# A change to a kernel

A Trainium2 kernel in raw Bass. Each change is traced through the code before it is run; then its result is given, and at the end why.

## The inputs

From the reference program:

~~~python
D_MODEL = 2048
BATCH = 1
SEQ = 512
DEPTH = 1
CHUNK = 64
MIX_WIDTH = D_MODEL
SSM_WIDTH = MIX_WIDTH // 2
POOL_WIDTH = MIX_WIDTH - SSM_WIDTH
SSM_GROUP = 16
SSM_GROUPS = SSM_WIDTH // SSM_GROUP
SSM_STATE = 64
POOL_WINDOWS = (2, 4, 8, 16)
POOL_GROUPS = len(POOL_WINDOWS)
POOL_GROUP = POOL_WIDTH // POOL_GROUPS
D_FF = ((8 * D_MODEL // 3 + 255) // 256) * 256
EPS = 1e-6
DT_MIN = 1e-3
DT_MAX = 1e-1
kernel_name = "hybrid_s5_multiscale_pool_block"
_drawn_inputs = setup_inputs
def setup_inputs(seed: int = 0) -> dict:
    key = jax.random.key(seed)
    ks = jax.random.split(key, 24)
    f32 = jnp.float32
    nrm = lambda k, shape, s: jax.random.normal(k, shape, f32) * s
    gain = lambda k, shape: 1.0 + 0.02 * jax.random.normal(k, shape, f32)
    G, P, H = SSM_GROUPS, SSM_STATE, SSM_GROUP
    lam_im0 = jnp.pi * jnp.arange(P, dtype=f32)
    return {
        "x": jax.random.normal(ks[0], (BATCH, SEQ, D_MODEL), f32),
        "norm_mix": gain(ks[1], (DEPTH, D_MODEL)),
        "w_in": nrm(ks[2], (DEPTH, D_MODEL, MIX_WIDTH), D_MODEL ** -0.5),
        "lambda_re": -0.5 + 0.01 * jax.random.normal(ks[3], (DEPTH, G, P), f32),
        "lambda_im": lam_im0 + 0.01 * jax.random.normal(ks[4], (DEPTH, G, P), f32),
        "log_step": jax.random.uniform(ks[5], (DEPTH, G), f32, math.log(DT_MIN), math.log(DT_MAX)),
        "b_re": nrm(ks[6], (DEPTH, G, P, H), (2.0 * H) ** -0.5),
        "b_im": nrm(ks[7], (DEPTH, G, P, H), (2.0 * H) ** -0.5),
        "c_re": nrm(ks[8], (DEPTH, G, H, P), (2.0 * P) ** -0.5),
        "c_im": nrm(ks[9], (DEPTH, G, H, P), (2.0 * P) ** -0.5),
        "d_skip": nrm(ks[10], (DEPTH, G, H), 1.0),
        "w_glu": nrm(ks[11], (DEPTH, SSM_WIDTH, SSM_WIDTH), SSM_WIDTH ** -0.5),
        "b_glu": nrm(ks[12], (DEPTH, SSM_WIDTH), 0.01),
        "w_pool": nrm(ks[13], (DEPTH, POOL_GROUPS, POOL_GROUP, POOL_GROUP), POOL_GROUP ** -0.5),
        "b_pool": nrm(ks[14], (DEPTH, POOL_GROUPS, POOL_GROUP), 0.01),
        "pool_scale": gain(ks[15], (DEPTH, POOL_WIDTH)),
        "w_out": nrm(ks[16], (DEPTH, MIX_WIDTH, D_MODEL), MIX_WIDTH ** -0.5),
        "norm_ffn": gain(ks[17], (DEPTH, D_MODEL)),
        "w_gate": nrm(ks[18], (DEPTH, D_MODEL, D_FF), D_MODEL ** -0.5),
        "w_up": nrm(ks[19], (DEPTH, D_MODEL, D_FF), D_MODEL ** -0.5),
        "w_down": nrm(ks[20], (DEPTH, D_FF, D_MODEL), D_FF ** -0.5),
        "norm_final": gain(ks[21], (D_MODEL,)),
    }
def setup_inputs(seed=0):
    import zlib
    import numpy as np
    out = dict(_drawn_inputs(seed))
    spreads = {}
    factors = {'norm_mix': 4.434,
     'lambda_re': 64.0,
     'lambda_im': 31.0,
     'log_step': 31.904,
     'b_re': 43.608,
     'b_im': 44.04,
     'c_re': 43.84,
     'c_im': 43.552,
     'b_glu': 186.409,
     'b_pool': 8.0,
     'pool_scale': 5.025,
     'norm_ffn': 12.511,
     'norm_final': 21.157}
    for name, (base, spread) in spreads.items():
        noise = np.random.default_rng([zlib.crc32(name.encode()), seed]).standard_normal(out[name].shape)
        drawn = base * np.exp(spread * noise) if base else spread * noise
        out[name] = __import__('jax').numpy.asarray(drawn.astype(out[name].dtype))
    for name, factor in factors.items():
        out[name] = (out[name] * factor).astype(out[name].dtype)
    return out
~~~

## The kernel

This version passes the check below. Parts that the changes do not touch are left out, as marked.

~~~python
import math
from contextlib import ExitStack
import concourse.bass as bass
from concourse import mybir
D_MODEL = 2048
SEQ = 512
SSM_WIDTH = 1024
GROUPS, STATE, GCH = 64, 64, 16
WINDOWS = (2, 4, 8, 16)
POOL_GROUP = 256
D_FF = ((8 * D_MODEL // 3 + 255) // 256) * 256
EPS = 1e-6
P = 128
KT = D_MODEL // P
NW = 512
CH = 8
NC = SEQ // CH
ROUNDS = 4
FG = D_FF // NW
RAW_SLOTS = 3
SPLIT_SLOTS = 3
LATE_SLOTS = 8 - SPLIT_SLOTS
def emit(nc, x, norm_mix, w_in, lambda_re, lambda_im, log_step, b_re, b_im, c_re, c_im, d_skip,
         w_glu, b_glu, w_pool, b_pool, pool_scale, w_out, norm_ffn, w_gate, w_up, w_down,
         norm_final, out):
    f32, f32r, i32 = mybir.dt.float32, mybir.dt.float32r, mybir.dt.int32
    ALU, ACT, AX = mybir.AluOpType, mybir.ActivationFunctionType, mybir.AxisListType
    mult, add, sub = ALU.mult, ALU.add, ALU.subtract
    base = (nc.sbuf_base + 63) // 64 * 64
    end = nc.sbuf_usable_end
    def at(name, shape, dt, offset):
        size = 4
        for n in shape[1:]:
            size *= n
        assert offset + size <= end, (name, offset, size, end)
        return nc.alloc_sbuf_tensor_at(name, shape, dt, offset=offset)
    KB = 1024
    R_H = base
    R_A = R_H + 64 * KB
    R_W = R_A + 32 * KB
    R_S = R_W + RAW_SLOTS * 4 * KB + SPLIT_SLOTS * 8 * KB
    H_hi = at("H_hi", [P, KT, SEQ], f32r, R_H)
    H_lo = at("H_lo", [P, KT, SEQ], f32r, R_H + 32 * KB)
    x_tok = at("x_tok", [P, 4, D_MODEL], f32, R_A)
    UG = at("UG", [P, 8, CH, NC], f32, R_A)
    V = at("V", [P, 8, CH, NC], f32, R_A + 16 * KB)
    res_tok = at("res_tok", [P, 4, D_MODEL], f32, R_A)
    raw = [at(f"raw{i}", [P, 2, NW], f32, R_W + 4 * KB * i) for i in range(RAW_SLOTS)]
    R_W2 = R_W + RAW_SLOTS * 4 * KB
    w_hi = [at(f"w_hi{i}", [P, 2, NW], f32r, R_W2 + 8 * KB * i) for i in range(SPLIT_SLOTS)]
    w_lo = [at(f"w_lo{i}", [P, 2, NW], f32r, R_W2 + 8 * KB * i + 4 * KB) for i in range(SPLIT_SLOTS)]
    top = [R_S]
    def take(name, shape, dt=f32, part=P):
        size = 4
        for n in shape:
            size *= n
        t = at(name, [part, *shape], dt, top[0])
        top[0] += (size + 31) // 32 * 32
        return t
    ident = take("ident", [P])
    ones = take("ones", [P])
    vecs = take("vecs", [P])
    rstd = take("rstd", [SEQ])
    ssq = take("ssq", [4, 4])
    rtok = take("rtok", [4])
    vtok = take("vtok", [4])
# ... lines 67 to 81 stand in the diff
    QR = [take(f"q{k}", [8, CH, GCH]) for k in ("re", "im")]
    zr = take("zr", [8, NC])
# ... lines 84 to 91 stand in the diff
    s_re = take("s_re", [8, NC + 1])
    s_im = take("s_im", [8, NC + 1])
    yt = at("yt", [64, CH, 2, P], f32, R_QT)
    tmp1024 = at("tmp1024", [P, 8, CH, GCH], f32, R_Q + 8 * KB)
    c_raw = [at(f"c_raw{k}", [P, 8, STATE], f32, R_Q + 2 * KB * k) for k in range(2)]
    b_raw = [at(f"b_raw{k}", [P, 4, 8, GCH], f32, R_QT + 2 * KB * k) for k in range(2)]
    t512 = [at(f"t512_{k}", [P, 32, GCH], f32, R_Q + 4 * KB + 2 * KB * k) for k in range(2)]
    pw = [at(f"pw{k}", [P, 4, 32], f32, R_Q + 4 * KB + 512 * k) for k in range(2)]
    pt = [at(f"pt{k}", [P, 32, 32], f32, R_A + 16 * KB + 4 * KB * k) for k in range(2)]
# ... lines 101 to 106 stand in the diff
    M_lo = at("M_lo", [P, 8, SEQ], f32r, R_T + 16 * KB)
    gsig = at("gsig", [P, 4, SEQ], f32, R_T + 32 * KB)
    pmix = at("pmix", [P, 4, SEQ], f32, R_T + 40 * KB)
    pl = [take(f"pl{k}", [CH, NC]) for k in range(2)]
    pl_s = take("pl_s", [2, CH])
    dpl = [at(f"dpl{k}", [P, CH, NC], f32, R_Q + 8 * KB + 2 * KB * k) for k in range(2)]
    dpl_s = at("dpl_s", [P, 2, CH], f32, R_Q + 12 * KB)
    F_hi = at("F_hi", [P, 4, SEQ], f32r, R_T)
    F_lo = at("F_lo", [P, 4, SEQ], f32r, R_T + 8 * KB)
    gate = at("gate", [P, 4, SEQ], f32, R_T + 16 * KB)
    fsq = at("fsq", [P, NW], f32, R_H)
# ... lines 118 to 125 stand in the diff
        def sem(name):
            return ctx.enter_context(nc.semaphore(name))
        free = [sem("half0_free"), sem("half1_free")]
        x_loaded = [sem(f"x_loaded{i}") for i in range(4)]
        raw_full = [sem(f"raw_full{i}") for i in range(RAW_SLOTS)]
        hi_done = sem("w_hi_done")
# ... lines 132 to 143 left out
        consts = sem("consts_ready")
        x_hi = sem("x_hi")
        x_lo = sem("x_lo")
        x_sq = sem("x_squares")
        trig_in = sem("trig_in")
        trig = sem("trig")
        chain = sem("dve_chain")
        gp_chain = sem("gp_chain")
        var_rdy = sem("mean_square_ready")
# ... lines 153 to 160 stand in the diff
        pooled = sem("pooled")
        pool_rdy = sem("pooled_split")
        g_rdy = sem("g_split")
        ms_rdy = sem("mixed_ssm_split")
        mp_rdy = sem("mixed_pool_split")
        silu_done = sem("silu_done")
# ... lines 167 to 174 left out
        jobs = {}
        uses = [0, 0]
        def job(name, half):
            jobs[name] = (half, uses[half], uses[half] + 1)
# ... lines 179 to 182 left out
        assert PER % RAW_SLOTS == 0 and PER % SPLIT_SLOTS == 0
        IN_COLS = (0, 1, 3, 2)
        after = {0: [("xt", 1)], 1: [("vec", 0)], 2: [("xt", 2)], 3: [("xt", 3)], 4: [("ct", 0)],
                 5: [("rms", 0)]}
        for r in range(ROUNDS):
# ... lines 188 to 191 left out
        for s, p in enumerate((P_OUT + 8, P_OUT + 16, P_OUT + 28, P_GATE)):
# ... lines 193 to 206 left out
        for number, (name, s, pairs) in enumerate(products):
# ... lines 208 to 214 left out
        aux_count = {name: n + 1 for n, name in enumerate(aux_order)}
        loop_uses = tuple(uses)
        G = jobs["gate"][0]
        LOOP = {"gate": (G, 0), "down0": (1 - G, 0), "down1": (G, 1), "down2": (1 - G, 1),
                "down3": (G, 2), "up": (1 - G, 2)}
        assert jobs["up"][0] == 1 - G
        LAST_HALF = (G, 1 - G, G, 1 - G)
        def split_slot(n):
            m = n - P_LAST
            if 0 <= m < LATE_SLOTS:
                return late[m]
            slot = (m - LATE_SLOTS if m >= 0 else n) % SPLIT_SLOTS
            return w_hi[slot], w_lo[slot]
        def slot_used(n):
            m = n - P_LAST
            if n < SPLIT_SLOTS or 0 <= m < LATE_SLOTS:
                return None
            return n - SPLIT_SLOTS + 1 - (LATE_SLOTS if m >= 0 else 0)
# ... lines 233 to 235 left out
        def wait_half(eng, name):
            half, need, _ = jobs[name]
            if need:
                eng.wait_ge(free[half], need)
            return half
        def wait_emptied(eng, name):
            half, _, then = jobs[name]
            eng.wait_ge(free[half], then)
        def wait_aux(eng, name):
            eng.wait_ge(aux_done, aux_count[name])
        def loop_free(name, i, after):
            half, nth = LOOP[name]
            return free[half], i * 3 + (loop_uses[half] + nth + after)
        def pair_src(w, rows, cols):
            return w[0, rows:rows + 2 * P, cols].rearrange("(k p) n -> p k n", p=P)
        def static_src(n):
            def cols(s):
                return slice(s * NW, (s + 1) * NW)
# ... lines 254 to 260 left out
                return w_pool[0, 2 * m:2 * m + 2, :, :].rearrange("g (k p) d -> p g k d", p=P)
            if n < P_GATE:
                s, _, m = out_pair(n)
                return pair_src(w_out, 256 * m, cols(s))
            if n < P_UP:
                return pair_src(w_gate, 256 * (n - P_GATE), cols(0))
# ... lines 267 to 272 stand in the diff
            s, a, o = 2 ** level, level_sums(sums, k, level), level_sums(sums, k, level + 1)
            if s < CH:
                step(engine.tensor_tensor(o[:, s:, :], a[:, s:, :], a[:, :CH - s, :], add))
                step(engine.tensor_tensor(o[:, 0:s, 1:], a[:, 0:s, 1:], a[:, CH - s:, :NC - 1], add))
                step(engine.tensor_copy(o[:, 0:s, 0:1], a[:, 0:s, 0:1]))
            else:
                step(engine.tensor_tensor(o[:, :, 1:], a[:, :, 1:], a[:, :, :NC - 1], add))
                step(engine.tensor_copy(o[:, :, 0:1], a[:, :, 0:1]))
            settle()
        def window_mean(engine, step, settle, sums, head, k):
            w, v, cur = WINDOWS[k // 2], V[:, k, :, :], level_sums(sums, k, levels(k))
            nj, ncol = min(w, CH), max(1, w // CH)
            for c in range(ncol):
                step(engine.tensor_tensor(head[:, c, 0:nj], cur[:, 0:nj, c], inv_n[:, c, 0:nj], mult))
            settle()
            for c in range(ncol):
                step(engine.tensor_tensor(head[:, c, 0:nj], head[:, c, 0:nj], v[:, 0:nj, c], sub))
            if engine is nc.vector:
                settle()
                step(engine.scalar_tensor_tensor(out=v, in0=cur, scalar=1.0 / w, in1=v,
                                                 op0=mult, op1=sub))
            else:
                step(engine.tensor_scalar(cur, cur, 1.0 / w, None, mult))
                settle()
                step(engine.tensor_tensor(v, cur, v, sub))
            settle()
            for c in range(ncol):
                ins = engine.tensor_copy(v[:, 0:nj, c], head[:, c, 0:nj])
                if c < ncol - 1:
                    step(ins)
# ... lines 303 to 305 left out
        def _(sp):
            def load(n, src, done=None):
                if n >= RAW_SLOTS:
                    sp.wait_ge(lo_done, n - RAW_SLOTS + 1 if done is None else done)
# ... lines 310 to 312 left out
                sp.dma_start(dst, src).then_inc(raw_full[n % RAW_SLOTS], 16)
            def load_x(s):
                for j in range(2):
                    sp.dma_start(x_tok[64 * j:64 * j + 64, :, NW * s:NW * s + NW],
                                 x[0].rearrange("(c t j) n -> j c t n", t=4, j=2)
                                 [j, :, :, NW * s:NW * s + NW]).then_inc(x_loaded[s], 16)
            def rows(v):
                return v.rearrange("o (r p) -> (o r) p", p=P)
            def load_vectors():
                for q in range(2):
                    sp.dma_start(lstep[64 * q:64 * q + 64, :, :],
                                  log_step[0].rearrange("(b q g) -> q b g", q=2, g=8)[q]
                                  .partition_broadcast(64)).then_inc(step_loaded, 16)
                for k, lam in enumerate((lambda_re, lambda_im)):
                    for b in range(4):
                        r0 = 64 + 32 * k + 8 * b
                        sp.dma_start(vec_rows[r0:r0 + 8, :].rearrange("g (q p) -> g q p", q=2),
                                      lam[0, 16 * b:16 * b + 16, :]
                                      .rearrange("(q g) p -> g q p", q=2)).then_inc(rows_loaded, 16)
                for src, r0, n in ((rows(norm_mix), 0, 16), (rows(norm_ffn), 16, 16),
                                   (rows(b_glu), 32, 8),
                                   (b_pool.rearrange("o k (r p) -> (o k r) p", p=P), 40, 8),
                                   (rows(pool_scale), 48, 8),
                                   (d_skip.rearrange("o (r g) h -> (o r) (g h)", g=8), 56, 8)):
                    sp.dma_start(vec_rows[r0:r0 + n, :], src).then_inc(rows_loaded, 16)
            def load_c():
                for k, cm in enumerate((c_re, c_im)):
                    sp.dma_start(c_raw[k][:, :, :],
                                  cm[0].rearrange("(b g) h p -> (g h) b p", g=8)).then_inc(c_loaded, 16)
            def load_b(q):
                for k, bm in enumerate((b_re, b_im)):
                    for b in range(4):
                        sp.dma_start(b_raw[k][64 * q:64 * q + 64, b, :, :],
# ... lines 346 to 352 left out
            def store_u(r):
                wait_emptied(sp, f"in{r // 2}")
                sp.dma_start(u_dram[2 * r:2 * r + 2].rearrange("b p k c -> p b k c"),
                             UG[:, 2 * r:2 * r + 2, :, :]).then_inc(u_stored, 16)
            def load_u8(r):
                sp.wait_ge(u_stored, 32 * (r // 2 + 1))
                if r:
                    wait_aux(sp, f"e{r - 1}")
                for d in range(CH):
# ... lines 362 to 369 stand in the diff
                    load_c()
                if n in (4, 5):
                    load_b(n - 4)
                for r in store_at.get(n, ()):
# ... lines 374 to 379 stand in the diff
                        sp.wait_ge(pool_rdy, 8)
                    load_x(n - (P_OUT + 6))
            with nc.sync.Fori(0, FG - 1) as i:
                for m in range(PER):
                    if m < 8:
                        src = w_gate[0, 256 * m:256 * m + 256, bass.ds(i * NW + NW, NW)]
                    elif m < 16:
# ... lines 387 to 392 left out
            for m in range(8):
                c, kp = divmod(m, 2)
                load(P_LAST + m, pair_src(w_down, (FG - 1) * NW + 256 * kp, slice(c * NW, (c + 1) * NW)))
            sp.dma_start(gfin[:, :], norm_final.partition_broadcast(P)).then_inc(gf_loaded, 16)
            for t in range(4):
                for part in range(2):
                    cs = slice(2 * NW * part, 2 * NW * (part + 1))
                    sp.wait_ge(o_rdy, 2 * t + part + 1)
                    for j in range(2):
                        sp.dma_start(out[0, 2 * t + j:SEQ:CH, cs], res_tok[64 * j:64 * j + 64, t, cs]) \
                            .then_inc(out_stored, 16)
            sp.wait_ge(out_stored, 16 * 16)
        @block.scalar
        def _(act):
            def round_hi(n, full=None, used=None):
# ... lines 408 to 411 left out
                nc.scalar.copy(split_slot(n)[0][:, :, :], raw[n % RAW_SLOTS][:, :, :]).then_inc(hi_done, 1)
            def h_tiles(kind, s):
                wait_aux(act, f"{kind}{s}")
                half = jobs[f"{kind}{s}"][0]
                for b in range(4):
                    k, tile = h_tile(kind, s, b)
                    nc.scalar.activation(H_hi[:, tile, :], ps[:, half, b, :], ACT.Copy,
                                         scale=vecs[:, k:k + 1]).then_inc(x_hi, 1)
            def square(t, rows_=x_tok, before=0):
                if before + t:
                    act.wait_ge(x_sq, before + t)
                nc.scalar.activation(sq_junk[:, :], rows_[:, t, :], ACT.Square,
                                     accum_out=ssq[:, t, 0:1]).then_inc(x_sq, 1)
# ... lines 425 to 442 left out
            nc.scalar.activation(par[:, 8, :], par[:, 6, :], ACT.Sin).then_inc(trig, 1)
            nc.scalar.activation(par[:, 9, :], par[:, 7, :], ACT.Sin).then_inc(trig, 1)
# ... lines 445 to 448 left out
            def small(kind, r):
                half = jobs[key(kind, r)][0]
                if kind == "a":
                    wait_aux(act, f"a{r}")
                    for b in range(4):
                        last = nc.scalar.copy(
# ... lines 455 to 460 stand in the diff
                    if r:
                        act.wait_ge(s_rdy, r)
                    for k, st in enumerate((s_re, s_im)):
                        last = nc.scalar.copy(st[:, :, 1:],
                                              ps[:, half, k, :].rearrange("p (g c) -> p g c", g=8))
                    last.then_inc(free[half], 1)
                elif kind == "i":
                    wait_aux(act, f"i{r}")
                    for b in range(4):
                        last = nc.scalar.copy(
                            yt[:, :, b // 2, 64 * (b % 2):64 * (b % 2) + 64]
                            .rearrange("c j (g h) -> c g j h", h=GCH),
                            ps[0:64, half, b, :].rearrange("c (g j h) -> c g j h", g=4, h=GCH))
                    last.then_inc(free[half], 1)
                elif kind == "y":
                    wait_aux(act, f"y{r}")
                    for q in range(2):
                        last = nc.scalar.activation(
                            UG[:, 2 * r + q, :, :], ps[:, half, q, :].rearrange("p (j c) -> p j c", j=CH),
                            ACT.Gelu)
                    last.then_inc(free[half], 1)
                elif kind == "rt":
                    h_tiles("rt", r)
            for n in range(6, P_LOOP):
# ... lines 485 to 488 left out
                for s in range(2):
                    if behind == P_GLU + 4 * s + 3:
                        act.wait_ge(w_used, behind + 1)
                        half = jobs[f"gl{s}"][0]
                        if s:
                            act.wait_ge(ms_rdy, 4)
                        for b in range(4):
                            last = nc.scalar.activation(gsig[:, b, :], ps[:, half, b, :], ACT.Sigmoid,
                                                        bias=vecs[:, 32 + 4 * s + b:33 + 4 * s + b])
                        last.then_inc(free[half], 1)
# ... lines 499 to 525 left out
                        act.wait_ge(fin_sq, m)
                    nc.scalar.activation(fsq[:, :], res_tok[:, t, NW * c:NW * c + NW], ACT.Square,
                                         accum_out=ssq[:, t, c:c + 1]).then_inc(fin_sq, 1)
                act.wait_ge(var_rdy, 3 + t)
                nc.scalar.activation(stok[:, t:t + 1], vtok[:, t:t + 1], ACT.Sqrt).then_inc(root_done, 1)
        @block.gpsimd
# ... lines 532 to 552 stand in the diff
                nc.gpsimd.tensor_tensor(lo[:, :, :], raw[n % RAW_SLOTS][:, :, :],
                                        hi[:, :, :].bitcast(f32), sub).then_inc(lo_done, 1)
            steps = [0]
            def step(ins):
                steps[0] += 1
                ins.then_inc(gp_chain, 1)
            def settle():
                gp.wait_ge(gp_chain, steps[0])
            pieces = [(k, level) for k in range(4, 8) for level in range(levels(k) + 1)]
# ... lines 562 to 567 stand in the diff
                    wait_emptied(gp, "in2")
                for k, level in pieces[:2]:
                    pieces.pop(0)
                    if level < levels(k):
                        shifted_add(nc.gpsimd, step, settle, pl, k, level)
                    else:
                        window_mean(nc.gpsimd, step, settle, pl, pl_s, k).then_inc(pooled, 1)
                        gp.wait_ge(pooled, k - 3)
# ... lines 576 to 582 left out
        def _(dve):
            steps = [0]
            def step(ins):
                steps[0] += 1
                ins.then_inc(chain, 1)
            def settle():
                dve.wait_ge(chain, steps[0])
            def tt(o, a, b, op):
                step(nc.vector.tensor_tensor(o, a, b, op))
            def ts(o, a, s1, s2, op0, op1=None):
                if op1 is None:
                    step(nc.vector.tensor_scalar(o, a, s1, None, op0))
                else:
                    step(nc.vector.tensor_scalar(o, a, s1, s2, op0, op1))
            def stt(o, a, s, b, op0, op1):
                step(nc.vector.scalar_tensor_tensor(out=o, in0=a, scalar=s, in1=b, op0=op0, op1=op1))
            def inverse_root(y, var, root, nth):
                dve.wait_ge(root_done, nth)
                step(nc.vector.reciprocal(y, root))
# ... lines 602 to 611 left out
            half = jobs["gains"][0]
            nc.vector.tensor_copy(vecs[:, 0:KT], ps[:, half, 0, 0:KT]).then_inc(free[half], 1)
            wait_emptied(dve, "gains")
            def h_tiles(kind, s):
                wait_aux(dve, f"{kind}{s}")
                half = jobs[f"{kind}{s}"][0]
                for b in range(4):
                    k, tile = h_tile(kind, s, b)
                    dve.wait_ge(x_hi, k + 1)
                    last = nc.vector.scalar_tensor_tensor(
                        out=H_lo[:, tile, :], in0=ps[:, half, b, :], scalar=vecs[:, k:k + 1],
# ... lines 623 to 625 left out
                last.then_inc(free[half], 1)
# ... lines 627 to 631 left out
            def mean_square(nth):
                dve.wait_ge(x_sq, 4 * nth)
                nc.vector.tensor_scalar(vtok[:, :], ssq[:, :, 0], 1.0 / D_MODEL, EPS, mult, add) \
                    .then_inc(var_rdy, 1)
            def take_rstd(name):
                wait_aux(dve, name)
                half = jobs[name][0]
                nc.vector.tensor_copy(rstd[:, :], ps[:, half, 0, :]).then_inc(free[half], 1)
                wait_emptied(dve, name)
            h_tiles("xt", 0)
            h_tiles("xt", 1)
            wait_aux(dve, "vec")
            half = jobs["vec"][0]
# ... lines 645 to 651 stand in the diff
            def exp_parts(src, two_n, f, em1):
                ts(f, src, -88.0, 88.0, ALU.max, ALU.min)
                settle()
                ts(two_n, f, LOG2E, MAGIC, mult, add)
                settle()
                ts(two_n, two_n, MAGIC, None, sub)
# ... lines 658 to 666 left out
                ts(pari[:, :], two_n, 127.0, 2.0 ** 23, add, mult)
                settle()
                step(nc.vector.tensor_copy(two_n, pari[:, :].bitcast(f32)))
# ... lines 670 to 690 left out
            settle()
            ts(v_[7], v_[6], -1.0, None, mult)
            settle()
            tt(v_[7], v_[7], v_[6], ALU.min)
            settle()
            nc.vector.tensor_scalar(v_[7], v_[7], math.pi / 2, None, add).then_inc(trig_in, 1)
# ... lines 697 to 703 stand in the diff
            half = jobs["ct"][0]
            step(nc.vector.tensor_copy(ct_re[:, :, :, :].rearrange("p b g h -> p (b g h)"),
                                       ps[:, half, 0, :]))
            nc.vector.tensor_scalar(ct_in[:, :, :, :].rearrange("p b g h -> p (b g h)"),
                                    ps[:, half, 1, :], -1.0, None, mult).then_inc(free[half], 1)
            wait_emptied(dve, "ct")
# ... lines 710 to 721 left out
            step(nc.vector.memset(lp_re[:, 0, :], 1.0))
            step(nc.vector.memset(lp_im[:, 0, :], 0.0))
# ... lines 724 to 732 left out
            step(nc.vector.reciprocal(v_[21], v_[16]))
# ... lines 734 to 753 left out
            def cols(v, n):
                return v.unsqueeze(2).to_broadcast([P, 32, n])
# ... lines 756 to 758 left out
            cmul((by_state(bb_re), by_state(bb_im)), (cols(v_[17], GCH), cols(v_[19], GCH)),
                 (by_state(b_raw[0]), by_state(b_raw[1])), t512[0][:, :, :], t512[1][:, :, :])
            for first, n, by in ((2, 1, 1), (3, 2, 2), (5, 4, 4)):
                fac = [t[:, by, :].unsqueeze(1).to_broadcast([P, n, 32]) for t in (lp_re, lp_im)]
# ... lines 763 to 766 left out
            shape4 = [P, 8, CH, GCH]
            tmp = tmp1024[:, :, :, :]
            Q_re, Q_im = QR[0][:, :, :, :], QR[1][:, :, :, :]
            def power(t, first, r):
                return t[:, first:first + CH, 8 * r:8 * r + 8].rearrange("p d g -> p g d") \
                    .unsqueeze(3).to_broadcast(shape4)
            def chan(t, r):
                return t[:, r, :, :].unsqueeze(2).to_broadcast(shape4)
            def build_q(r):
# ... lines 776 to 778 left out
                tt(tmp, power(lp_im, 0, r), chan(bb_im, r), mult)
                settle()
                tt(Q_re, Q_re, tmp, sub)
                tt(Q_im, power(lp_re, 0, r), chan(bb_im, r), mult)
                settle()
                tt(tmp, power(lp_im, 0, r), chan(bb_re, r), mult)
# ... lines 785 to 795 stand in the diff
                tt(tmp, power(lp_im, 1, r), chan(ct_in, r), mult)
                settle()
                tt(Q_re, Q_re, tmp, add)
                tt(Q_im, power(lp_re, 1, r), chan(ct_in, r), mult)
                settle()
                tt(tmp, power(lp_im, 1, r), chan(ct_re, r), mult)
# ... lines 802 to 819 stand in the diff
                                                   scalar=vecs[:, k:k + 1], in1=BD[:, q, 0, :],
                                                   op0=mult, op1=add).then_inc(bd_rdy, 1)
            def states(r):
                wait_emptied(dve, f"e{r}")
                pc, pn = ph_c[:, 8 * r:8 * r + 8, :], ph_s[:, 8 * r:8 * r + 8, :]
# ... lines 825 to 836 left out
                for z in (zr, zi):
                    for g in range(8):
                        rho = v_[10][:, 8 * r + g:8 * r + g + 1].to_broadcast([P, NC])
                        step(nc.vector.tensor_tensor_scan(z[:, g, :], rho, z[:, g, :], 0.0, mult, add))
# ... lines 841 to 848 left out
                settle()
                nc.vector.tensor_tensor(S_im, S_im, ZT, add).then_inc(s_rdy, 1)
                dve.wait_ge(s_rdy, r + 1)
            def small(kind, r):
                if kind == "a" and r == ROUNDS - 1:
# ... lines 854 to 863 stand in the diff
                step(nc.vector.tensor_copy(hi, src))
                settle()
                nc.vector.tensor_tensor(lo, src, hi.bitcast(f32), sub).then_inc(done, 1)
            def projection(s):
                dve.wait_ge(w_used, 8 * s + 8)
                half, first = jobs[f"in{s}"][0], 4 * IN_COLS[s]
                for b in range(4):
                    dst = (UG, V)[first // 8][:, first % 8 + b, :, :]
                    ins = nc.vector.tensor_tensor(
                        dst, ps[:, half, b, :].rearrange("p (j c) -> p j c", j=CH),
                        rstd[:, :].rearrange("p (j c) -> p j c", j=CH), mult)
                ins.then_inc(free[half], 1)
# ... lines 876 to 896 left out
            step(nc.vector.memset(ph_c[:, :, 0:1], 1.0))
            step(nc.vector.memset(ph_s[:, :, 0:1], 0.0))
# ... lines 899 to 908 left out
            for pair in range(9, P_GLU):
                if pair % 8 == 7:
                    if pair == P_GLU - 1:
                        for k in range(4, 6):
                            split_g(k)
                    projection(pair // 8)
# ... lines 915 to 921 stand in the diff
                step(window_mean(nc.vector, step, settle, dpl, dpl_s, k))
                settle()
                split_pooled(k)
            for k in range(6, 8):
                split_g(k)
# ... lines 927 to 935 left out
            def pool_mixed(s):
                dve.wait_ge(w_used, P_POOL + s + 1)
                half = jobs[f"po{s}"][0]
                for b in range(4):
                    k = 4 * s + b
                    ins = nc.vector.tensor_scalar(pmix[:, b, :], ps[:, half, b, :], vecs[:, 40 + k:41 + k],
                                                  vecs[:, 48 + k:49 + k], add, mult)
                ins.then_inc(free[half], 1)
# ... lines 944 to 960 left out
            for s in range(4):
                dve.wait_ge(w_used, P_OUT + 8 * s + 8)
                dve.wait_ge(x_loaded[s], 64)
                half = jobs[f"wo{s}"][0]
                for t in range(4):
                    cell = (slice(None), t, slice(NW * s, NW * s + NW))
                    ins = nc.vector.tensor_tensor(res_tok[cell], ps[:, half, t, :], x_tok[cell], add)
                ins.then_inc(free[half], 1)
# ... lines 969 to 972 left out
            def gate_out(half, used):
                dve.wait_ge(w_used, used)
                for b in range(4):
                    ins = nc.vector.tensor_tensor(gate[:, b, :], ps[:, half, b, :], rstd[:, :], mult)
                ins.then_inc(free[half], 1)
# ... lines 978 to 982 left out
            def up_out(half, used, scaled, freed, ff, new):
                dve.wait_ge(w_used, used)
                dve.wait_ge(scaled_rdy, scaled)
                for b0 in (0, 2):
                    for b in (b0, b0 + 1):
                        ins = nc.vector.tensor_tensor(gate[:, b, :], ps[:, half, b, :], gate[:, b, :],
# ... lines 989 to 992 left out
                    else:
                        ins.then_inc(free[half], 1)
# ... lines 995 to 1001 left out
            gate_out(jobs["gate"][0], P_UP)
            gate_scale(1)
            half, _, then = jobs["up"]
            up_out(half, P_LOOP, 4, (free[half], then), 1, 1)
            with nc.vector.Fori(0, FG - 1) as i:
                dve.wait_ge(ff_rdy, i * 4 + 4)
                gate_out(LOOP["gate"][0], i * PER + (P_LOOP + 8))
                for c in range(4):
                    half = LOOP[f"down{c}"][0]
                    dve.wait_ge(w_used, i * PER + (P_LOOP + 8 + 2 * c + 2))
                    for t in range(4):
                        cell = res_tok[:, t, NW * c:NW * c + NW]
                        ins = nc.vector.tensor_tensor(cell, ps[:, half, t, :], cell, add)
                    ins.then_inc(free[half], 1)
# ... lines 1016 to 1020 left out
            for t in range(4):
                for c in range(4):
                    dve.wait_ge(down_done, 4 * t + c + 1)
                    cell = res_tok[:, t, NW * c:NW * c + NW]
                    nc.vector.tensor_tensor(cell, ps[:, LAST_HALF[t], c, :], cell, add).then_inc(fin_rdy, 1)
                dve.wait_ge(fin_sq, 4 * t + 4)
                ts_ = slice(t, t + 1)
                step(nc.vector.tensor_reduce(rtok[:, ts_], ssq[:, t, :], AX.X, add))
# ... lines 1029 to 1032 left out
                for part in range(2):
                    cs = slice(2 * NW * part, 2 * NW * (part + 1))
# ... lines 1035 to 1038 left out
        def _(pe):
            mm = nc.tensor.matmul
            def three(o, a, b, first, last):
                (ah, al), (bh, bl) = a, b
                for part, (a_, b_) in enumerate(((ah, bh), (ah, bl), (al, bh))):
                    ins = mm(o, a_, b_, start=first and part == 0, stop=last and part == 2)
                return ins
            def weight_pair(n, half, acts, first, last):
                wh, wl = split_slot(n)
                for kt in range(2):
                    for b in range(4):
                        cs = slice(P * b, P * b + P)
                        ins = three(ps[:, half, b, :], (wh[:, kt, cs], wl[:, kt, cs]), acts[kt],
                                    first and kt == 0, last and kt == 1)
                return ins
            def h_at(k):
# ... lines 1055 to 1061 stand in the diff
                .then_inc(aux_done, 1)
            def small(kind, r):
                half = wait_half(pe, key(kind, r))
                if kind in ("xt", "rt"):
                    if kind == "xt":
                        pe.wait_ge(x_loaded[r], 32)
# ... lines 1068 to 1070 left out
                    for b in range(4):
                        for t in range(4):
                            k = 4 * r + b
                            ins = nc.tensor.transpose(ps[:, half, b, P * t:P * t + P],
                                                      rows_[:, t, P * k:P * k + P], ident[:, :])
                elif kind == "vec":
                    pe.wait_ge(rows_loaded, 16 * 14)
                    ins = nc.tensor.transpose(ps[:, half, 0, 0:P], vec_rows[:, :], ident[:, :])
                elif kind == "ct":
                    pe.wait_ge(c_loaded, 32)
                    for k in range(2):
                        for b in range(4):
                            ins = nc.tensor.transpose(
                                ps[:, half, k, P * b:P * b + P],
                                c_raw[k][:, 2 * b:2 * b + 2, :].rearrange("p b s -> p (b s)"), ident[:, :])
                elif kind in ("rms", "rms2"):
                    pe.wait_ge(diag_rdy, 4 if kind == "rms" else 8)
                    ins = mm(ps[:, half, 0, :], ones[:, :], diag[:, :, :].rearrange("p t n -> p (t n)"),
                             start=True, stop=True)
                elif kind == "a":
                    pe.wait_ge(q_rdy, r + 1)
                    for k in range(2):
                        for g in range(8):
                            ins = nc.tensor.transpose(
# ... lines 1095 to 1110 stand in the diff
                    for k in range(2):
                        for q in range(2):
                            rows = slice(64 * q, 64 * q + 64)
                            for g in range(8):
                                ins = mm(ps[rows, half, k, NC * g:NC * g + NC], QT[:, k, g, rows],
                                         U8[:, q, g, :], start=True, stop=True)
# ... lines 1117 to 1125 stand in the diff
                                         QR[k][rows, g, :, :].rearrange("p j h -> p (j h)"),
                                         start=k == 0, stop=k == 1)
                elif kind == "y":
                    wait_emptied(pe, f"i{r}")
                    pe.wait_ge(bd_rdy, 2 * (r + 1))
                    for q in range(2):
                        o = ps[:, half, q, :]
                        for d in range(CH):
                            mm(o[:, NC * d:], BD[:, q, d, :],
                               UG[:, 2 * r + q, 0:CH - d, :].rearrange("p j c -> p (j c)"),
                               start=d == 0, stop=False)
                        for j in range(CH):
                            ins = mm(o[:, NC * j:NC * j + NC], yt[:, j, q, :], ident[0:64, 0:NC],
                                     start=False, stop=j == CH - 1)
                ins.then_inc(aux_done, 1)
            small("xt", 0)
            for n in range(P_GLU):
                s, m = divmod(n, 8)
                half = jobs[f"in{s}"][0]
# ... lines 1145 to 1148 left out
                elif s == 0:
# ... lines 1150 to 1154 left out
            for n in range(P_GLU, P_POOL):
                s, m = divmod(n - P_GLU, 4)
                half = jobs[f"gl{s}"][0]
# ... lines 1158 to 1165 left out
            for s in range(2):
# ... lines 1167 to 1171 left out
                for b in range(4):
                    g, mt = divmod(b, 2)
                    for kt in range(2):
                        cs = slice(256 * kt + P * mt, 256 * kt + P * mt + P)
                        ins = three(ps[:, half, b, :], (wh[:, g, cs], wl[:, g, cs]),
                                    h_at(8 + 4 * s + 2 * g + kt), kt == 0, kt == 1)
                ins.then_inc(w_used, 1)
            def token_pair(n, half, acts, first, last):
                wh, wl = split_slot(n)
                for kt in range(2):
                    ah, al = acts[kt]
                    for t in range(4):
                        ts_ = slice(P * t, P * t + P)
                        ins = three(ps[:, half, t, :], (ah[:, ts_], al[:, ts_]),
                                    (wh[:, kt, :], wl[:, kt, :]), first and kt == 0, last and kt == 1)
                return ins
            for n in range(P_OUT, P_GATE):
                s, place, m = out_pair(n)
                half = jobs[f"wo{s}"][0]
# ... lines 1191 to 1232 left out
            for t in range(4):
                half, ts_ = LAST_HALF[t], slice(P * t, P * t + P)
                if t < 2:
                    pe.wait_ge(free[half], loop_uses[half] + 3 * (FG - 1))
                for c in range(4):
                    if t >= 2:
                        pe.wait_ge(fin_rdy, 4 * (t - 2) + c + 1)
                    for k in range(4):
# ... lines 1241 to 1247 left out
                        ins = three(ps[:, half, c, :], (F_hi[:, k, ts_], F_lo[:, k, ts_]),
# ... lines 1249 to 1253 left out
def kernel(**inputs):
# ... lines 1255 to 1260 left out
    for name in _INS:
        a = np.ascontiguousarray(inputs[name])
        arrays[f"in_{name}"] = a
        args.append(nc.dram_tensor(f"in_{name}", a.shape, mb.dt.from_np(a.dtype), kind="ExternalInput").ap())
    args.append(nc.dram_tensor("out_0", (1, SEQ, D_MODEL), mb.dt.float32, kind="ExternalOutput").ap())
# ... lines 1266 to 1268 left out
~~~

## The check

Each version is built for the chip and then run in the instruction-level simulator with its race detector on. The run must end, and the outputs must be finite and agree with the reference within bounds. A version can fail by a data race, a semaphore race, a deadlock, NaN or inf, wrong values, a read of memory that it has not written, or a refusal by the build. The simulator fills memory that was never written with NaN and refuses most reads of bytes that still belong to an earlier tile.

## Change 1, to the kernel above

~~~diff
--- before.py
+++ after.py
@@ -67,15 +67,13 @@
     stok = take("stok", [4])
     inv_n = take("inv_n", [2, CH])
     R_T = top[0]
-    mask = take("mask", [8, GCH])
     bb_re = take("bb_re", [4, 8, GCH])
     bb_im = take("bb_im", [4, 8, GCH])
     ct_re = take("ct_re", [4, 8, GCH])
     ct_in = take("ct_in", [4, 8, GCH])
     lp_re = take("lp_re", [CH + 1, 32])
     lp_im = take("lp_im", [CH + 1, 32])
-    par = take("par", [24, 32])
-    pari = take("pari", [32], i32)
+    par = take("par", [22, 32])
     ph_c = take("ph_c", [32, NC])
     ph_s = take("ph_s", [32, NC])
     R_Q = top[0]
@@ -84,8 +82,7 @@
     zi = take("zi", [8, NC])
     zt = take("zt", [8, NC])
     BD = take("BD", [2, CH, P])
-    Q2 = [at(f"q2{k}", [P, CH, 8, GCH], f32, top[0] - 8 * KB + 4 * KB * n)
-          for n, k in enumerate(("re", "im"))]
+    taps = take("taps", [2, 8, GCH])
     R_QT = top[0]
     QT = take("QT", [2, 8, P])
     U8 = take("U8", [2, 8, NC])
@@ -101,6 +98,7 @@
     vec_rows = at("vec_rows", [P, P], f32, R_QT + 4 * KB)
     gain_rows = at("gain_rows", [KT, P], f32, R_QT + 6 * KB)
     lstep = at("lstep", [P, 4, 8], f32, R_QT + 5 * KB)
+    pari = at("pari", [P, 32], i32, R_QT + 5 * KB + 128)
     sq_junk = at("sq_junk", [P, D_MODEL], f32, R_Q + 14 * KB)
     diag = at("diag", [P, 4, P], f32, R_Q + 8 * KB)
     M_hi = at("M_hi", [P, 8, SEQ], f32r, R_T)
@@ -118,8 +116,9 @@
     gfin = at("gfin", [P, D_MODEL], f32, R_T + 24 * KB)
     late = [[at(f"late_{part}{m}", [P, 2, NW], f32r, R_T + (32 + 8 * m + 4 * k) * KB)
              for k, part in enumerate(("hi", "lo"))] for m in range(LATE_SLOTS)]
-    assert R_T + (32 + 8 * LATE_SLOTS) * KB <= top[0]
+    assert R_T + (32 + 8 * LATE_SLOTS) * KB <= end
     u_dram = nc.dram_tensor("u_dram", (8, P, CH, NC), f32).ap()
+    taps_dram = nc.dram_tensor("taps_dram", (ROUNDS, CH, GCH, 2, 8, GCH), f32).ap()
     ctx = ExitStack()
     with ctx:
         ps = ctx.enter_context(nc.psum_tensor("ps", [P, 2, 4, 512], f32))
@@ -153,8 +152,10 @@
         root_done = sem("root_done")
         diag_rdy = sem("diag_ready")
         q_rdy = sem("q_ready")
-        q2_rdy = sem("q2_ready")
         r_rdy = sem("r_ready")
+        bd_clear = sem("bd_clear")
+        taps_stored = sem("taps_stored")
+        bd_loaded = sem("bd_loaded")
         bd_rdy = sem("bd_ready")
         s_cleared = sem("s_cleared")
         s_rdy = sem("s_ready")
@@ -267,6 +268,7 @@
             return pair_src(w_up, 256 * (n - P_UP), cols(0))
         def levels(k):
             return WINDOWS[k // 2].bit_length() - 1
+        IDENT, ALL_CONSTS = 3, 3 + 2 * CH
         def level_sums(sums, k, level):
             return V[:, k, :, :] if level == 0 else sums[level % 2][:, :, :]
         def shifted_add(engine, step, settle, sums, k, level):
@@ -362,8 +364,23 @@
                     sp.dma_start(U8[16 * d:16 * d + 16, :, :, :],
                                  u_dram[2 * r:2 * r + 2, :, CH - 1 - d, :]
                                  .rearrange("q (g h) c -> h q g c", h=GCH)).then_inc(u8_loaded, 16)
+            def move_taps(r):
+                wait_emptied(sp, f"b{r}")
+                sp.dma_start(taps_dram[r].rearrange("d k q g h -> (d k) (q g h)"),
+                             taps[:, :, :, :].rearrange("p q g h -> p (q g h)")).then_inc(taps_stored, 16)
+                if r == 0:
+                    sp.wait_ge(bd_clear, 1)
+                else:
+                    wait_aux(sp, f"y{r - 1}")
+                sp.wait_ge(taps_stored, 16 * (r + 1))
+                for g in range(8):
+                    blk = slice(GCH * g, GCH * g + GCH)
+                    sp.dma_start(BD[blk, :, :, blk],
+                                 taps_dram[r][:, :, :, g, :].rearrange("d k q h -> k q d h")) \
+                        .then_inc(bd_loaded, 16)
             store_at = {13: (0, 1), 21: (2, 3)}
             u8_at = {13: 0, 17: 1, 23: 2, 29: 3}
+            taps_at = {15: 0, 21: 1, 27: 2, 33: 3}
             for n in range(RAW_SLOTS, P_LOOP):
                 load(n, static_src(n))
                 if n == 3:
@@ -374,6 +391,8 @@
                     store_u(r)
                 if n in u8_at:
                     load_u8(u8_at[n])
+                if n in taps_at:
+                    move_taps(taps_at[n])
                 if P_OUT + 6 <= n < P_OUT + 10:
                     if n == P_OUT + 6:
                         sp.wait_ge(ms_rdy, 8)
@@ -455,6 +474,12 @@
                             QT[:, b // 2, 4 * (b % 2):4 * (b % 2) + 4, :],
                             ps[:, half, b, :].rearrange("p (g q) -> p g q", g=4))
                     last.then_inc(free[half], 1)
+                elif kind == "b":
+                    wait_aux(act, f"b{r}")
+                    if r:
+                        act.wait_ge(taps_stored, 16 * r)
+                    nc.scalar.copy(taps[:, :, :, :].rearrange("p q g h -> p q (g h)"),
+                                   ps[:, half, 0:2, 0:P]).then_inc(free[half], 1)
                 elif kind == "e":
                     wait_aux(act, f"e{r}")
                     act.wait_ge(s_cleared, 2)
@@ -532,21 +557,12 @@
         def _(gp):
             nc.gpsimd.memset(ident[:, :], 0.0).then_inc(consts, 1)
             nc.gpsimd.memset(ones[:, :], 1.0).then_inc(consts, 1)
-            nc.gpsimd.memset(mask[:, :, :], 1.0).then_inc(consts, 1)
-            gp.wait_ge(consts, 3)
+            gp.wait_ge(consts, 2)
             nc.gpsimd.affine_select(out=ident[:, :], in_=ident[:, :], compare_op=ALU.not_equal, fill=1.0,
                                     base=0, pattern=[[-1, P]], channel_multiplier=1).then_inc(consts, 1)
-            nc.gpsimd.affine_select(out=mask[:, :, :], in_=mask[:, :, :], compare_op=ALU.is_ge, fill=0.0,
-                                    base=0, pattern=[[-GCH, 8], [0, GCH]], channel_multiplier=1) \
-                .then_inc(consts, 1)
-            gp.wait_ge(consts, 5)
-            nc.gpsimd.affine_select(out=mask[:, :, :], in_=mask[:, :, :], compare_op=ALU.is_ge, fill=0.0,
-                                    base=GCH - 1, pattern=[[GCH, 8], [0, GCH]], channel_multiplier=-1) \
-                .then_inc(consts, 1)
             for c in range(2):
                 for j in range(CH):
                     nc.gpsimd.memset(inv_n[:, c, j:j + 1], 1.0 / (CH * c + j + 1)).then_inc(consts, 1)
-            ALL_CONSTS = 6 + 2 * CH
             def rest_lo(n, done=None):
                 gp.wait_ge(hi_done, n + 1 if done is None else done)
                 hi, lo = split_slot(n)
@@ -562,6 +578,9 @@
             gp.wait_ge(consts, ALL_CONSTS)
             for n in range(P_LOOP):
                 rest_lo(n)
+                if n == 8:
+                    gp.wait_ge(x_sq, 4)
+                    nc.gpsimd.memset(BD[:, :, :, :], 0.0).then_inc(bd_clear, 1)
                 if n < 26:
                     continue
                 if n == 26:
@@ -645,7 +664,7 @@
             nc.vector.tensor_copy(vecs[:, KT:P], ps[:, half, 0, KT:P]).then_inc(free[half], 1)
             wait_emptied(dve, "vec")
             lr, li = vecs[:, 64:96], vecs[:, 96:128]
-            v_ = [par[:, k, :] for k in range(24)]
+            v_ = [par[:, k, :] for k in range(22)]
             LOG2E, MAGIC = 1.0 / math.log(2.0), 1.5 * 2.0 ** 23
             LN2_HI = 0.693145751953125
             LN2_LO = math.log(2.0) - LN2_HI
@@ -697,7 +716,7 @@
             mean_square(1)
             h_tiles("xt", 2)
             exp_parts(v_[4], v_[0], v_[1], v_[2])
-            dve.wait_ge(consts, 6)
+            dve.wait_ge(consts, IDENT)
             spread_rms(1)
             h_tiles("xt", 3)
             wait_aux(dve, "ct")
@@ -785,11 +804,6 @@
                 settle()
                 nc.vector.tensor_tensor(Q_im, Q_im, tmp, add).then_inc(q_rdy, 1)
                 dve.wait_ge(q_rdy, r + 1)
-                if r:
-                    wait_aux(dve, f"y{r - 1}")
-                for k in range(2):
-                    nc.vector.tensor_copy(Q2[k][:, :, :, :].rearrange("p d g h -> p g d h"),
-                                          QR[k][:, :, :, :]).then_inc(q2_rdy, 1)
             def build_r(r):
                 wait_aux(dve, f"b{r}")
                 tt(Q_re, power(lp_re, 1, r), chan(ct_re, r), mult)
@@ -802,18 +816,8 @@
                 settle()
                 nc.vector.tensor_tensor(Q_im, Q_im, tmp, sub).then_inc(r_rdy, 1)
                 dve.wait_ge(r_rdy, r + 1)
-            def taps(r):
-                wait_aux(dve, f"b{r}")
-                half = jobs[f"b{r}"][0]
-                mk = mask[:, :, :].rearrange("p g h -> p (g h)").unsqueeze(1).to_broadcast([P, 4, P])
-                for b in range(4):
-                    ins = nc.vector.tensor_tensor(
-                        BD[:, b // 2, 4 * (b % 2):4 * (b % 2) + 4, :],
-                        ps[:, half, b, :].rearrange("p (d m) -> p d m", d=4), mk, mult)
-                    if b < 3:
-                        step(ins)
-                ins.then_inc(free[half], 1)
-                settle()
+            def skip(r):
+                dve.wait_ge(bd_loaded, 16 * 8 * (r + 1))
                 for q in range(2):
                     k = 56 + 2 * r + q
                     nc.vector.scalar_tensor_tensor(out=BD[:, q, 0, :], in0=ident[:, :],
@@ -854,10 +858,10 @@
                     for k in range(4):
                         split_g(k)
                 elif kind == "b":
-                    taps(r)
+                    build_r(r)
                 elif kind == "e":
-                    build_r(r)
                     states(r)
+                    skip(r)
                 elif kind == "i" and r + 1 < ROUNDS:
                     build_q(r + 1)
             def split_tile(src, hi, lo, done):
@@ -915,7 +919,7 @@
                 for kind, r in after.get(pair, []):
                     small(kind, r)
             wait_emptied(dve, "in3")
-            dve.wait_ge(consts, 6 + 2 * CH)
+            dve.wait_ge(consts, ALL_CONSTS)
             for k in range(4):
                 for level in range(levels(k)):
                     shifted_add(nc.vector, step, settle, dpl, k, level)
@@ -1055,7 +1059,7 @@
                 return H_hi[:, k, :], H_lo[:, k, :]
             def m_at(k):
                 return M_hi[:, k, :], M_lo[:, k, :]
-            pe.wait_ge(consts, 6)
+            pe.wait_ge(consts, IDENT)
             pe.wait_ge(gains_loaded, 16)
             half = wait_half(pe, "gains")
             nc.tensor.transpose(ps[:, half, 0, 0:KT], gain_rows[:, :], ident[0:KT, 0:KT]) \
@@ -1095,16 +1099,14 @@
                                 ps[:, half, 2 * k + g // 4, P * (g % 4):P * (g % 4) + P],
                                 QR[k][:, g, :, :].rearrange("p d h -> p (d h)"), ident[:, :])
                 elif kind == "b":
-                    pe.wait_ge(q2_rdy, 2 * (r + 1))
-                    for q in range(2):
-                        rows = slice(64 * q, 64 * q + 64)
-                        for d in range(CH):
-                            o = ps[:, half, 2 * q + d // 4, P * (d % 4):P * (d % 4) + P]
-                            mm(o, Q2[0][rows, d, :, :].rearrange("p g h -> p (g h)"), ct_re[rows, r, :, :].rearrange("p g h -> p (g h)"),
-                               start=True, stop=False)
-                            ins = mm(o, Q2[1][rows, d, :, :].rearrange("p g h -> p (g h)"),
-                                     ct_in[rows, r, :, :].rearrange("p g h -> p (g h)"),
-                                     start=False, stop=True)
+                    for g in range(8):
+                        for q in range(2):
+                            rows = slice(64 * q, 64 * q + 64)
+                            col = GCH * g
+                            for k, c_ in enumerate((ct_re, ct_in)):
+                                ins = mm(ps[:, half, q, col:col + GCH],
+                                         QR[k][rows, g, :, :].rearrange("p d h -> p (d h)"),
+                                         c_[rows, r, g, :], start=k == 0, stop=k == 1)
                 elif kind == "e":
                     wait_emptied(pe, f"a{r}")
                     pe.wait_ge(u8_loaded, 16 * CH * (r + 1))
@@ -1117,9 +1119,9 @@
                 elif kind == "i":
                     pe.wait_ge(s_rdy, r + 1)
                     pe.wait_ge(r_rdy, r + 1)
-                    for q in range(2):
-                        rows = slice(64 * q, 64 * q + 64)
-                        for g in range(8):
+                    for g in range(8):
+                        for q in range(2):
+                            rows = slice(64 * q, 64 * q + 64)
                             o = ps[0:64, half, 2 * q + g // 4, P * (g % 4):P * (g % 4) + P]
                             for k, st in enumerate((s_re, s_im)):
                                 ins = mm(o, st[rows, g, 0:NC],
~~~

### Trace

1. Hunks in order.
- `mask` is removed, `par` goes from 24 to 22 rows, `pari` leaves the stack.
- The `Q2` alias is removed; `taps` [P,2,8,16] is taken after `BD`.
- `pari` is placed at R_QT+5K+128.
- The `late` assert now compares with `end`; `taps_dram` is new.
- `q2_rdy` is removed; `bd_clear`, `taps_stored`, `bd_loaded` are new.
- IDENT=3, ALL_CONSTS=19.
- SP `move_taps` runs at n=15, 21, 27, 33.
- ACT gets kind "b": PSUM to `taps`, frees the half.
- GpSimd loses the mask work and gains a `BD` memset at n=8.
- DVE: `v_` 22, `consts` waits, Q2 copies removed, `taps(r)` becomes `skip(r)`, `build_r` moves to "b".
- PE: `consts` wait, new "b" matmuls in banks 0 and 1, "i" loops swapped to g outer, q inner.

2. Layout. Removed above R_Q: mask 512, par 256, pari 128, so R_Q drops 896 bytes. QR takes R_Q+0..8K, zr/zi/zt 8..14K, BD 14..22K, taps 22..23K, R_QT = R_Q+23K. Net growth is 128 bytes.
R_Q-R_T = 4×2048 + 2×1152 + 2816 + 16384 = 29696. The top is then 29696 + 23552 + QT 8192 + U8 4096 + s 2×2080 = 69696, below 72K = 73728, hence the new assert. `late` ended at R_T+72K before and R_T is unmoved, so `at` accepted it already. The old sum gives 69568, which disagrees with the old assert; `pl` (4096) and `pl_s` (64) are taken later and bring it to 73728 exactly. Resolved. The new top is 73856, 128 bytes more; the value of `end` is not printed, so this cannot be summed exactly against the limit.
`pari` follows `lstep` (128 bytes at +5K) and ends before `gain_rows` at +6K. The highest printed `v_` index is 21.

3. Overlays on `pl`. `late` ends at R_T+73728 and overlaps `pl`, which is finished by P_OUT. M_hi, M_lo, gsig and pmix cover R_T..48K. `BD` is now 44032..52224 and overlaps `pmix` (40960..49152) as it did at 44928. `pool_mixed` waits `w_used` at P_POOL, after PE's y3 in matmul order.

4. Constants. Two memsets give 2, `gp.wait_ge(consts, 2)`, the select gives 3, sixteen memsets give 19. Can `consts>=3` be met by an `inv_n` memset instead of the select? All increments come from one engine whose queue is strict FIFO per Q7 core, and an instruction completes when all eight cores finish, so each core ends the select before its memset. The third increment is the select.

5. `BD` memset. `sq_junk` is R_Q+14K..22K, exactly `BD`. `gp.wait_ge(x_sq, 4)` puts the memset after the first four squares. The second set of squares (rms2) follows the `wo` results, long after y3. SP waits `bd_clear` 1 at r=0.

6. PSUM written-bits in "b". Each group (g,q) is two adjacent matmuls, start then accumulate, into bank q columns 16g..16g+16. A later start clears bits of the bank but not data, and finished groups are never added to again. ACT reads `ps[:, half, 0:2, 0:P]`; all 128 columns × 128 partitions are written, since the stationary is 64×128. Output partition is (d,h_in), column (g,h_out), matching `"d k q g h -> (d k) (q g h)"`. The load places [k,q,d,h] into `BD[blk,:,:,blk]`, the same block diagonal the mask left.

7. Removed wait `q2_rdy`. "b" reads `QR`; PE already waited `q_rdy >= r+1` in a{r}, provided a precedes b (the order lines are left out; the r=0 names and `build_r`'s place imply a, b, e, i, y). `build_r` waits `wait_aux(dve, b{r})` before rewriting `QR`; matmuls complete in program order, so a{r}'s transposes are also done. `build_q(r+1)` lost `wait_aux y{r}`, which guarded only Q2 over BD.

8. Row tiles. In "b", q=0 uses array rows 0..63 and writes bank 0, q=1 uses rows 64..127 and writes bank 1. Different row tiles never target the same bank within the job. In "i", q=0 writes banks 0,1 and q=1 banks 2,3. The Trainium skill, PSUM page, forbids only different row tiles on one bank at once. Across jobs on the same half, `wait_half` waits on the evacuation. In "e", outputs differ by column tile with full rows. No collision arises from interleaving.

9. `taps` traffic. SP waits `wait_emptied(b{r})`, incremented by ACT's copy, then stores. ACT at r waits `taps_stored >= 16r`. One store is in flight at a time: SP waits 16(r+1) before its loads, and store r+1 is issued later. Values 16, 32, 48, 64 are each met only by a full store.

10. `BD` traffic. Loads of round r wait y{r-1} (PE's reads finished); PE y{r-1} waited `bd_rdy` 2r, so skip(r-1)'s read-modify-write is finished too. `skip(r)` waits `bd_loaded` 128, 256, 384, 512. Can round r+1's increments fill it? They are issued after y{r}, which follows skip(r). No. `skip` adds ident×d onto `BD[:, q, 0, :]`; the diagonal lies inside the blocks, reloaded each round, and off-block cells get 0+0. The eight DMAs write disjoint partitions. Last dimension is 16 contiguous floats, descriptors 256 per DMA. The patterns have four dimensions on both sides, with (q,d) mergeable on SBUF only; `load_u8` has a similar "h q g c" form, and the Trainium skill does not state a dimension limit.

11. Deadlock. SP blocks in `move_taps(r)` right after issuing load n = 15+6r, so weights to pair n are issued. It needs b{r} emptied by ACT and y{r-1}. The `after` schedule for rounds is left out. `load_u8(r)` at 13, 17, 23, 29 waits e{r-1}, so e{r-1} falls near 17+6(r-1) or earlier: e0 by about pair 17. b{r} precedes e{r}, y{r-1} falls near it. `store_u` at 13 waits in0 and in1 is needed at 21. ACT runs `small` "behind" its `round_hi(n)`, so the b{r} copy may queue behind `round_hi` of later pairs whose loads SP has not issued. ACT already serves "a" and "e" in this manner and SP waits e{r-1}, but the offset is unprinted. With SPLIT_SLOTS=3, `round_hi(n)` needs pair n-3 used, so a lag up to three pairs is plausible; the chosen n must be at least pair(b)+lag. The printed lines show no cycle.
Forward direction: y{r} needs skip(r), which needs `move_taps(r)`; at n=15 SP's `load(15)` needs only `lo_done` 13. GpSimd's memset at n=8 needs `x_sq` 4, early. y3 needs n=33 issued: `lo_done` 31, reachable while PE is near pair 28 to 30. No certain cycle.

12. Does ACT dispatch "b"? `small` computes `jobs[key(kind, r)]` for any kind and falls through unknown ones, so it was called generically; exactly one `free` increment remains per b job.

13. Weighing. No printed line gives a certain fault. The possible ones rank as: a deadlock between `taps_at` and the unprinted schedule, a build refusal of the four-dimensional DMA or the extra 128 bytes, then a race. The riskiest new access is the DMA write into `BD`, closed by `wait_aux(sp, f"y{r - 1}")`, `bd_clear` and `dve.wait_ge(bd_loaded, 16 * 8 * (r + 1))`. The forecast is a pass.

Verdict before the run: it passes the check (chance of passing: 66 in 100).

### Result

The version passed the check.

## Why change 1 passed

A near version failed with a data race:

~~~text
PsumBankConflict: PSUM bank conflict (core 0): PE WRITE(ps) and the earlier PE WRITE(ps) both use PSUM bank 4, partitions 0-31, and nothing orders them: the earlier instruction is PE instruction #357 and engine PE is only synchronized with PE instructions through #331. PSUM collision: two Tensor Engine matmuls from different row tiles (stationary operands at SBUF partitions 0 and 64, tiling mode 64x128) write the same PSUM bank quadrant (partitions 0-127 and 0-127) without ordering. The PE array runs different row tiles of one tiling mode concurrently; on trn2 this is NRT error 1004 (PSUM_COLLISION) at 4 or more fp32 columns per matmul and silently wrong sums at 1-2 columns.
[cut]
~~~

From that version to this one:

~~~diff
--- before.py
+++ after.py
@@ -479,6 +479,6 @@
                     if r:
                         act.wait_ge(taps_stored, 16 * r)
-                    nc.scalar.copy(taps[:, :, :, :].rearrange("p q g h -> p (q g h)"),
-                                   ps[:, half, 0, 0:2 * P]).then_inc(free[half], 1)
+                    nc.scalar.copy(taps[:, :, :, :].rearrange("p q g h -> p q (g h)"),
+                                   ps[:, half, 0:2, 0:P]).then_inc(free[half], 1)
                 elif kind == "e":
                     wait_aux(act, f"e{r}")
@@ -1103,7 +1103,7 @@
                         for q in range(2):
                             rows = slice(64 * q, 64 * q + 64)
-                            col = P * q + GCH * g
+                            col = GCH * g
                             for k, c_ in enumerate((ct_re, ct_in)):
-                                ins = mm(ps[:, half, 0, col:col + GCH],
+                                ins = mm(ps[:, half, q, col:col + GCH],
                                          QR[k][rows, g, :, :].rearrange("p d h -> p (d h)"),
                                          c_[rows, r, g, :], start=k == 0, stop=k == 1)
~~~

The easiest place to break was the new "b" job on PE. Its q loop alternates `rows = slice(64 * q, 64 * q + 64)`, so the stationary `QR[k][rows, g, :, :]` starts at partition 0, then 64: two row tiles, each writing all 128 PSUM partitions, with no wait between them.

The deciding rule comes from the Trainium skill, PSUM page: different row tiles may not access one bank at the same time, and software must keep them apart. The message agrees.

`ps[:, half, q, col:col + GCH]` keeps it right: q=0 writes bank 0 of the half, q=1 bank 1. The near version wrote `ps[:, half, 0, col:col + GCH]` with `col = P * q + GCH * g`: disjoint columns, one bank. With `ps` shaped `[P, 2, 4, 512]`, half 1 with index 0 is bank 4, the bank named. The message's partitions 0 and 64, mode 64x128 and outputs 0-127 fit these lines, so #357 is likely one of these matmuls. At 16 fp32 columns each, message and skill page both give error 1004 on trn2; chip not run.

ACT's copy follows the new layout, `ps[:, half, 0:2, 0:P]`, filling the same 256 columns of `taps`. The swapped "i" loop is safe likewise: `2 * q + g // 4` gives banks 0,1 against 2,3.

The trace in hindsight. The forecast was right. Step 8 decided it, placing the two row tiles of "b" on banks 0 and 1, the exact fault the near version hit.

Step 2 is false in "below 72K = 73728, hence the new assert": by its own later sum the full top, with `pl` and `pl_s`, is R_T+73856, which is above R_T+73728, so the old assert would still have held. Step 11's "`lo_done` 31, reachable while PE is near pair 28 to 30" agrees with `slot_used`: pair 30's split needs 30-3+1 = 28 pairs used, so PE has finished pair 27 and is at pair 28 or later.

Step 2 rested on the value of `end`, which is not printed, and steps 7 and 11 on left-out lines (round order, `after`); step 12 inferred ACT's dispatch; step 10 leaned on `load_u8`. The result settles for build and simulator: the 128 extra bytes fit, the DMA pattern is accepted, `taps_at` does not deadlock. Chip: not run.

To carry over. When a change rewrites matmul loops of one tiling mode whose operands start at different SBUF partitions (0 and 64) and whose outputs share PSUM partitions, work out the PSUM bank index per row tile: disjoint columns of one bank are not enough, so each row tile needs its own bank, or a wait or an explicit drain between them.
